# Second feed-forward product rebuilt as a seven-product Winograd scheme, with operands staged through DRAM and pools opened and closed by phase

A Trainium2 kernel in Tile, reviewed for correctness before it was run.

## The reference

~~~python
import jax, jax.numpy as jnp
from jax import lax
import numpy as np
D_MODEL = 2048
BATCH = 1
SEQ = 512
DEPTH = 1
CHUNK = 64
Q_BLOCK = 2 * CHUNK
POOL_WIDTH = D_MODEL // 2
POOL_WINDOWS = (2, 4, 8, 16)
POOL_GROUPS = len(POOL_WINDOWS)
POOL_GROUP_WIDTH = POOL_WIDTH // POOL_GROUPS
SB_WIDTH = D_MODEL - POOL_WIDTH
SB_HEAD_DIM = 128
SB_HEADS = SB_WIDTH // SB_HEAD_DIM
MIX_WIDTH = POOL_WIDTH + SB_WIDTH
IN_PROJ_WIDTH = POOL_WIDTH + 3 * SB_WIDTH
D_FF = 4 * D_MODEL
DEEPNORM_ALPHA = (2.0 * DEPTH) ** 0.25
DEEPNORM_BETA = (8.0 * DEPTH) ** -0.25
LN_EPS = 1e-5
kernel_name = "hybrid_pool_stickbreaking_deepnorm_block"
def layer_norm(x, g, b):
    xf = x.astype(jnp.float32)
    mu = jnp.mean(xf, axis=-1, keepdims=True)
    var = jnp.mean(jnp.square(xf - mu), axis=-1, keepdims=True)
    y = (xf - mu) * lax.rsqrt(var + LN_EPS)
    return (y * g.astype(jnp.float32) + b.astype(jnp.float32)).astype(x.dtype)
def multi_scale_pool(u, w_pool, pool_scale):
    b, s, _ = u.shape
    ug = u.reshape(b, s, POOL_GROUPS, POOL_GROUP_WIDTH).astype(jnp.float32)
    csum = jnp.concatenate(
        [jnp.zeros((b, 1, POOL_GROUPS, POOL_GROUP_WIDTH), jnp.float32),
         jnp.cumsum(ug, axis=1)], axis=1)
    t = jnp.arange(s, dtype=jnp.int32)
    windows = jnp.asarray(POOL_WINDOWS, dtype=jnp.int32)
    start = jnp.maximum(t[:, None] + 1 - windows[None, :], 0)
    count = (t[:, None] + 1 - start).astype(jnp.float32)
    group_idx = jnp.arange(POOL_GROUPS, dtype=jnp.int32)[None, :]
    c_start = csum[:, start, group_idx]
    mean = (csum[:, 1:] - c_start) / count[None, :, :, None]
    y = mean - ug
    y = jnp.einsum('bsgc,gcd->bsgd', y, w_pool.astype(jnp.float32))
    y = y * pool_scale.astype(jnp.float32)[None, None]
    return y.reshape(b, s, POOL_WIDTH).astype(u.dtype)
def stick_breaking_attention(q, k, v):
    b, s, h, dh = q.shape
    n_blocks = s // Q_BLOCK
    scale = 1.0 / np.sqrt(dh).astype(np.float32)
    qb = q.reshape(b, n_blocks, Q_BLOCK, h, dh).transpose(1, 0, 2, 3, 4)
    key_pos = jnp.arange(s, dtype=jnp.int32)
    def one_block(args):
        qi, i = args
        z = jnp.einsum('bqhd,bkhd->bhqk', qi, k).astype(jnp.float32) * scale
        q_pos = i * Q_BLOCK + jnp.arange(Q_BLOCK, dtype=jnp.int32)
        mask = (key_pos[None, :] < q_pos[:, None])[None, None]
        log_not = jnp.where(mask, jax.nn.log_sigmoid(-z), 0.0)
        after = lax.cumsum(log_not, axis=3, reverse=True) - log_not
        a = jnp.where(mask, jnp.exp(jax.nn.log_sigmoid(z) + after), 0.0)
        return jnp.einsum('bhqk,bkhd->bqhd', a.astype(v.dtype), v)
    out = lax.map(one_block, (qb, jnp.arange(n_blocks, dtype=jnp.int32)))
    return out.transpose(1, 0, 2, 3, 4).reshape(b, s, h * dh)
def setup_inputs(seed: int = 0) -> dict:
    key = jax.random.key(seed)
    ks = jax.random.split(key, 16)
    f32 = jnp.float32
    x = jax.random.normal(ks[0], (BATCH, SEQ, D_MODEL), f32)
    ln_in_g = 1.0 + 0.02 * jax.random.normal(ks[1], (D_MODEL,), f32)
    ln_in_b = 0.02 * jax.random.normal(ks[2], (D_MODEL,), f32)
    w_in = jax.random.normal(ks[3], (DEPTH, D_MODEL, IN_PROJ_WIDTH), f32) * D_MODEL ** -0.5
    w_pool = jax.random.normal(ks[4], (DEPTH, POOL_GROUPS, POOL_GROUP_WIDTH, POOL_GROUP_WIDTH), f32) * POOL_GROUP_WIDTH ** -0.5
    pool_scale = 1.0 + 0.02 * jax.random.normal(ks[5], (DEPTH, POOL_GROUPS, POOL_GROUP_WIDTH), f32)
    w_out = jax.random.normal(ks[6], (DEPTH, MIX_WIDTH, D_MODEL), f32) * (MIX_WIDTH ** -0.5 * DEEPNORM_BETA)
    ln1_g = 1.0 + 0.02 * jax.random.normal(ks[7], (DEPTH, D_MODEL), f32)
    ln1_b = 0.02 * jax.random.normal(ks[8], (DEPTH, D_MODEL), f32)
    w_ff1 = jax.random.normal(ks[9], (DEPTH, D_MODEL, D_FF), f32) * D_MODEL ** -0.5
    b_ff1 = 0.02 * jax.random.normal(ks[10], (DEPTH, D_FF), f32)
    w_ff2 = jax.random.normal(ks[11], (DEPTH, D_FF, D_MODEL), f32) * (D_FF ** -0.5 * DEEPNORM_BETA)
    b_ff2 = 0.02 * jax.random.normal(ks[12], (DEPTH, D_MODEL), f32)
    ln2_g = 1.0 + 0.02 * jax.random.normal(ks[13], (DEPTH, D_MODEL), f32)
    ln2_b = 0.02 * jax.random.normal(ks[14], (DEPTH, D_MODEL), f32)
    return {"x": x, "ln_in_g": ln_in_g, "ln_in_b": ln_in_b, "w_in": w_in,
            "w_pool": w_pool, "pool_scale": pool_scale, "w_out": w_out,
            "ln1_g": ln1_g, "ln1_b": ln1_b, "w_ff1": w_ff1, "b_ff1": b_ff1,
            "w_ff2": w_ff2, "b_ff2": b_ff2, "ln2_g": ln2_g, "ln2_b": ln2_b}
def reference(x, ln_in_g, ln_in_b, w_in, w_pool, pool_scale, w_out,
              ln1_g, ln1_b, w_ff1, b_ff1, w_ff2, b_ff2, ln2_g, ln2_b):
    b, s, _ = x.shape
    h = layer_norm(x, ln_in_g, ln_in_b)
    for layer in range(DEPTH):
        u = jnp.einsum('bsd,de->bse', h, w_in[layer])
        u_pool = u[..., :POOL_WIDTH]
        q, k, v = jnp.split(u[..., POOL_WIDTH:], 3, axis=-1)
        q = q.reshape(b, s, SB_HEADS, SB_HEAD_DIM)
        k = k.reshape(b, s, SB_HEADS, SB_HEAD_DIM)
        v = v.reshape(b, s, SB_HEADS, SB_HEAD_DIM)
        y_pool = multi_scale_pool(u_pool, w_pool[layer], pool_scale[layer])
        y_sb = stick_breaking_attention(q, k, v)
        mix = jnp.concatenate([y_pool, y_sb], axis=-1)
        mix = jnp.einsum('bse,ed->bsd', mix, w_out[layer])
        h = layer_norm(DEEPNORM_ALPHA * h + mix, ln1_g[layer], ln1_b[layer])
        f = jnp.einsum('bsd,df->bsf', h, w_ff1[layer]) + b_ff1[layer]
        f = jnp.square(jax.nn.relu(f))
        f = jnp.einsum('bsf,fd->bsd', f, w_ff2[layer]) + b_ff2[layer]
        h = layer_norm(DEEPNORM_ALPHA * h + f, ln2_g[layer], ln2_b[layer])
    return h
_drawn_inputs = setup_inputs
def setup_inputs(seed=0):
    import zlib
    import numpy as np
    out = dict(_drawn_inputs(seed))
    spreads = {}
    factors = {'pool_scale': 8.0,
     'ln1_g': 2.709,
     'ln1_b': 2.765,
     'b_ff1': 4.694,
     'b_ff2': 18.186,
     'ln2_g': 7.614,
     'ln2_b': 7.713,
     'ln_in_b': 6.111}
    for name, (base, spread) in spreads.items():
        noise = np.random.default_rng([zlib.crc32(name.encode()), seed]).standard_normal(out[name].shape)
        drawn = base * np.exp(spread * noise) if base else spread * noise
        out[name] = __import__('jax').numpy.asarray(drawn.astype(out[name].dtype))
    for name, factor in factors.items():
        out[name] = (out[name] * factor).astype(out[name].dtype)
    return out
~~~

## The kernel before

This version passed the check below.

~~~python
import math
from contextlib import ExitStack
import concourse.bass as bass
import concourse.tile as tile
from concourse import mybir
from concourse.masks import make_identity
from concourse._compat import with_exitstack
F32 = mybir.dt.float32
F32R = mybir.dt.float32r
AF = mybir.ActivationFunctionType
ALU = mybir.AluOpType
P = 128
N = 512
WINDOWS = (2, 4, 8, 16)
PAD = 16
EPS = 1e-5
ALPHA = 2.0 ** 0.25
@with_exitstack
def block_kernel(
    ctx: ExitStack,
    tc: tile.TileContext,
    vecs: bass.AP,
    x: bass.AP,
    ln_in_g: bass.AP,
    ln_in_b: bass.AP,
    w_in: bass.AP,
    w_pool: bass.AP,
    w_out: bass.AP,
    ln1_g: bass.AP,
    ln1_b: bass.AP,
    w_ff1: bass.AP,
    w_ff2: bass.AP,
    b_ff2: bass.AP,
    ln2_g: bass.AP,
    ln2_b: bass.AP,
    out: bass.AP,
):
    nc = tc.nc
    D = x.shape[2]
    S = x.shape[1]
    DFF = w_ff1.shape[2]
    KC = D // P
    NT = S // P
    NQ = D // N
    HEADS = 8
    PW = D // 2
    QK_SCALE = 1.0 / math.sqrt(P)
    x2 = x[0]
    out2 = out[0]
    w_in2, w_out2 = w_in[0], w_out[0]
    w1, w2 = w_ff1[0], w_ff2[0]
    const = ctx.enter_context(tc.tile_pool(name="const", bufs=1))
    slots = ctx.enter_context(tc.tile_pool(name="slots", bufs=1))
    wp = ctx.enter_context(tc.tile_pool(name="wp", bufs=2))
    tmp = ctx.enter_context(tc.tile_pool(name="tmp", bufs=2))
    small = ctx.enter_context(tc.tile_pool(name="small", bufs=2))
    ps_mm = ctx.enter_context(tc.tile_pool(name="ps_mm", bufs=5, space=bass.MemoryType.PSUM))
    ps_aux = ctx.enter_context(tc.tile_pool(name="ps_aux", bufs=3, space=bass.MemoryType.PSUM))
    def slot(i, name, dt=F32R):
        return slots.tile([P, N], dt, tag=f"s{i}", name=name)
    def mm_bank(name):
        return ps_mm.tile([P, N], F32, tag="mm", name=name)
    def aux_bank(name):
        return ps_aux.tile([P, N], F32, tag="aux", name=name)
    def f(ap):
        return ap.bitcast(F32)
    def after(ins, earlier):
        tc.add_manual_dep(ins.ins, earlier.ins.name, mybir.DependencyInfo(
            mybir.DependencyClass.Sync, mybir.DependencyReason.DATA), reason="whole bank")
    def big(i, name):
        return slots.tile([P, 4, N], F32R, tag=f"b{i}", name=name)
    def rows_tile(i, name, dt=F32):
        return slots.tile([P, NQ, N], dt, tag=f"y{i}", name=name)
    xt = [None] * NT
    def load_x(tb, cut=1):
        xt[tb] = rows_tile(tb, f"x_{tb}")
        rows = x2[tb * P:(tb + 1) * P, :].rearrange("p (q n) -> p q n", n=N)
        for q in range(0, NQ, NQ // cut):
            nc.sync.dma_start(xt[tb][:, q:q + NQ // cut, :], rows[:, q:q + NQ // cut, :])
    load_x(0, NQ)
    vecT = const.tile([P, vecs.shape[1]], F32, name="vecT")
    nc.scalar.dma_start(vecT, vecs)
    nc.scalar.preload_act_table(AF.Sqrt)
    load_x(1)
    ident = const.tile([P, P], F32, name="ident")
    make_identity(nc, ident)
    strict_f = tmp.tile([P, PAD + N], F32, tag="full", name="strict_f")[:, :P]
    nc.gpsimd.memset(strict_f, 1.0)
    nc.gpsimd.affine_select(out=strict_f, in_=strict_f, compare_op=ALU.is_gt, fill=0.0,
                            base=0, pattern=[[-1, P]], channel_multiplier=1)
    strict = const.tile([P, P], F32R, name="strict")
    nc.vector.tensor_copy(strict, strict_f)
    ones_f = tmp.tile([P, PAD + N], F32, tag="full", name="ones_f")[:, :P]
    nc.vector.memset(ones_f, 1.0)
    ones = const.tile([P, P], F32R, name="ones")
    nc.vector.tensor_copy(ones, ones_f)
    cmask = const.tile([P, 2 * P], F32, name="cmask")
    nc.gpsimd.memset(cmask, 1.0)
    nc.gpsimd.affine_select(out=cmask, in_=cmask, compare_op=ALU.is_gt, fill=0.0,
                            base=-P, pattern=[[1, 2 * P]], channel_multiplier=-1)
    inv_cnt = const.tile([P, PAD], F32, name="inv_cnt")
    for t in range(PAD):
        nc.gpsimd.memset(inv_cnt[:, t:t + 1], 1.0 / (t + 1))
    eps_t = const.tile([P, 1], F32, name="eps_t")
    nc.vector.memset(eps_t, EPS)
    g_in = vecT[:, 0:KC]
    b_in = vecT[:, KC:2 * KC]
    g_1 = vecT[:, 2 * KC:3 * KC]
    b_1 = vecT[:, 3 * KC:4 * KC]
    p_sc = vecT[:, 4 * KC:4 * KC + 8]
    NF = DFF // P
    b_f1 = vecT[:, 4 * KC + 8:4 * KC + 8 + NF]
    def row_stats(t, name, keep, earlier=None):
        st = small.tile([P, NQ, 6], F32, name=f"st_{name}", tag="st")
        for q in range(NQ):
            bn = nc.vector.bn_stats(st[:, q, :], t[:, q, :])
            if earlier:
                after(bn, earlier)
        return finish_stats(st, name, keep)
    def finish_stats(st, name, keep):
        mv = keep.tile([P, 2], F32, name=f"mv_{name}", tag=f"mv_{name}")
        nc.vector.bn_aggr(mv, st.rearrange("p a b -> p (a b)"))
        v = small.tile([P, 1], F32, name=f"v_{name}", tag="v")
        nc.vector.tensor_scalar_add(v, mv[:, 1:2], EPS)
        sd = small.tile([P, 1], F32, name=f"sd_{name}", tag="sd")
        nc.scalar.activation(sd, mv[:, 1:2], AF.Sqrt, bias=eps_t)
        r = small.tile([P, 1], F32, name=f"r_{name}", tag="r")
        nc.vector.reciprocal(r, sd)
        a = small.tile([P, 1], F32, name=f"a_{name}", tag="a")
        nc.vector.tensor_scalar(a, r, v, r, op0=ALU.mult, op1=ALU.mult)
        nc.vector.tensor_scalar(a, a, -0.5, 1.5, op0=ALU.mult, op1=ALU.add)
        rs = keep.tile([P, 1], F32, name=f"rs_{name}", tag=f"rs_{name}")
        nc.vector.tensor_tensor(rs, r, a, op=ALU.mult)
        return mv[:, 0:1], rs
    GK = 2
    def parts_of(raw, name):
        wh, wl = [], []
        for i in range(GK):
            h = wp.tile([P, N], F32R, tag="wh", bufs=4, name=f"wh_{name}_{i}")
            l = wp.tile([P, N], F32R, tag="wl", bufs=4, name=f"wl_{name}_{i}")
            nc.scalar.copy(h, raw[:, i, :])
            nc.vector.tensor_tensor(l, raw[:, i, :], f(h), op=ALU.subtract)
            wh.append(h)
            wl.append(l)
        return wh, wl
    def weights(src, name):
        raw = wp.tile([P, GK, N], F32, tag="raw", bufs=3, name=f"raw_{name}")
        with tc.high_priority(offset=600):
            nc.sync.dma_start(raw, src)
            return parts_of(raw, name)
    def product(src_of, kcs, xh, xl, names, stationary_w, beside=None):
        banks = [mm_bank(n) for n in names]
        for g in range(0, len(kcs), GK):
            wh, wl = weights(src_of(g), f"{names[0]}_{g}")
            for i in range(GK):
                kc = kcs[g + i]
                first, last = g + i == 0, g + i == len(kcs) - 1
                for j, bank in enumerate(banks):
                    js = slice(j * P, (j + 1) * P)
                    if stationary_w:
                        ops = ((wh[i][:, js], xh[kc]), (wh[i][:, js], xl[kc]), (wl[i][:, js], xh[kc]))
                    else:
                        ops = ((xh[kc][:, js], wh[i]), (xh[kc][:, js], wl[i]), (xl[kc][:, js], wh[i]))
                    for n, (a, b) in enumerate(ops):
                        mm = nc.tensor.matmul(bank, a, b, start=first and n == 0, stop=last and n == 2)
            if beside:
                beside(g // GK, mm)
        return banks
    def cols(w, c0, order=None):
        def src_of(g):
            k0 = (order[g] if order else g) * P
            return w[k0:k0 + GK * P, c0:c0 + N].rearrange("(c p) n -> p c n", p=P)
        return src_of
    def split_from(bank, hi, lo, scale=1.0):
        nc.scalar.activation(hi, bank, AF.Copy, scale=scale)
        nc.vector.scalar_tensor_tensor(lo, bank, scale, f(hi), op0=ALU.mult, op1=ALU.subtract)
    all_kc = list(range(KC))
    def resident(src_of, kcs, dst, name, hi_copy=None, lo_eng=None, between=(), spare=False):
        for g in range(0, len(kcs), GK):
            if spare and 6 <= g < 14:
                raw = [wp.tile([P, N], F32, tag=t, bufs=4, name=f"raw_{name}_{g}_{t}") for t in ("wh", "wl")]
                for i in range(GK):
                    nc.sync.dma_start(raw[i], src_of(g)[:, i, :])
            else:
                raw = wp.tile([P, GK, N], F32, tag="raw", bufs=3, name=f"raw_{name}_{g}")
                nc.sync.dma_start(raw, src_of(g))
                if spare:
                    raw = [raw[:, i, :] for i in range(GK)]
            if g in between:
                load_x(between[g])
            for i, (h, l, r) in enumerate(dst(g, raw)):
                (hi_copy(g + i) if hi_copy else nc.scalar.copy)(h, r)
                (lo_eng or nc.vector).tensor_tensor(l, r, f(h), op=ALU.subtract)
    def each(base, his, los, name):
        def dst(g, raw):
            for i in range(GK):
                his[g + i] = slot(base + 2 * (g + i), f"{name}h{g + i}")
                los[g + i] = slot(base + 2 * (g + i) + 1, f"{name}l{g + i}")
                yield his[g + i], los[g + i], raw[i] if isinstance(raw, list) else raw[:, i, :]
        return dst
    vh, vl = [None] * 2, [None] * 2
    def v_tiles(half):
        vh[half] = rows_tile(2 * half, f"vh{half}", F32R)
        vl[half] = rows_tile(2 * half + 1, f"vl{half}", F32R)
    def v_out(half, tb, bank):
        split_from(bank, vh[half][:, tb, :], vl[half][:, tb, :])
    def v_block(half):
        banks = product(cols(w_in2, PW + 2 * PW + half * N), all_kc, hTh, hTl,
                        [f"v{half}_{tb}" for tb in range(NT)], False)
        v_tiles(half)
        for tb, bank in enumerate(banks):
            v_out(half, tb, bank)
    def rows_first(bank, tb, xh, xl, wh, wl, kcs, earlier=None):
        ts_ = slice(tb * P, (tb + 1) * P)
        last = len(kcs) - 1
        for n, kc in enumerate(kcs):
            nc.tensor.matmul(bank, xh[kc][:, ts_], wh[n], start=n == 0, stop=False)
            nc.tensor.matmul(bank, xl[kc][:, ts_], wh[n], start=False, stop=False)
        for n, kc in enumerate(kcs):
            mm = nc.tensor.matmul(bank, xh[kc][:, ts_], wl[n], start=False, stop=n == last)
            if earlier and n == 6:
                after(mm, earlier)
    def three(bank, a, b, first, last):
        (ah, al), (bh, bl) = a, b
        for n, (l, r) in enumerate(((ah, bh), (ah, bl), (al, bh))):
            mm = nc.tensor.matmul(bank, l, r, start=first and n == 0, stop=last and n == 2)
        return mm
    hTh_t = [big(g, f"hTh{g}") for g in range(4)]
    hTl_t = [big(4 + g, f"hTl{g}") for g in range(4)]
    hTh = [hTh_t[kc // 4][:, kc % 4, :] for kc in range(KC)]
    hTl = [hTl_t[kc // 4][:, kc % 4, :] for kc in range(KC)]
    stats0 = []
    wvh, wvl = [None] * KC, [None] * KC
    v0_banks = []
    done = []
    turned = [[] for _ in range(NT)]
    def norm_in(tb):
        mu, rs = row_stats(xt[tb], f"in{tb}", const, done[min(2 * tb - 1, NQ - 1)] if tb else None)
        done.clear()
        stats0.append((mu, rs))
        ts_ = slice(tb * P, (tb + 1) * P)
        for q in range(NQ):
            xq = xt[tb][:, q, :]
            nc.vector.tensor_scalar(xq, xq, mu, rs, op0=ALU.subtract, op1=ALU.mult)
            pt = aux_bank(f"pt{tb}_{q}").rearrange("p (c t) -> p c t", t=P)
            full = (tmp.tile([P, N], F32, tag="w", bufs=3, name=f"full{tb}_{q}") if q % 2 else
                    tmp.tile([P, PAD + N], F32, tag="full", name=f"full{tb}_{q}")[:, :N]).rearrange(
                "p (c t) -> p c t", t=P)
            for c in range(4):
                kc = 4 * q + c
                tr = nc.tensor.transpose(pt[:, c, :], xq[:, c * P:(c + 1) * P], ident)
            turned[tb].append(tr)
            for c in range(4):
                kc = 4 * q + c
                after(nc.scalar.activation(full[:, c, :], pt[:, c, :], AF.Identity,
                                           scale=g_in[:, kc:kc + 1], bias=b_in[:, kc:kc + 1]), tr)
            nc.vector.tensor_copy(hTh_t[q][:, :, ts_], full)
            done.append(nc.vector.tensor_tensor(hTl_t[q][:, :, ts_], full, f(hTh_t[q][:, :, ts_]), op=ALU.subtract))
    norm_in(0)
    resident(cols(w_in2, 3 * PW), all_kc, each(32, wvh, wvl, "wv"), "wv",
             lambda c: nc.vector.tensor_copy if c == 0 or c % 2 else nc.scalar.copy,
             nc.gpsimd,
             {8: 2, 14: 3}, True)
    norm_in(1)
    for tb in range(NT):
        if 2 <= tb + 1 < NT:
            norm_in(tb + 1)
        bank = mm_bank(f"v0_{tb}")
        rows_first(bank, tb, hTh, hTl, wvh, wvl, all_kc,
                   turned[tb + 1][2] if 2 <= tb + 1 < NT else None)
        v0_banks.append(bank)
    v_tiles(0)
    for tb, bank in enumerate(v0_banks):
        v_out(0, tb, bank)
    mixh, mixl = [None] * KC, [None] * KC
    def qk_src(pair):
        def src_of(g):
            k0 = g * P
            return [w_in2[k0:k0 + GK * P, PW + o + pair * 256:PW + o + pair * 256 + 256].rearrange(
                "(c p) n -> p c n", p=P) for o in (0, PW)]
        return src_of
    def qk_block(pair):
        names = [f"qk{pair}_{j}" for j in range(4)]
        banks = [mm_bank(n) for n in names]
        for g in range(0, KC, GK):
            raw = wp.tile([P, GK, N], F32, tag="raw", bufs=3, name=f"raw_qk{pair}_{g}")
            with tc.high_priority(offset=600):
                for o, s in enumerate(qk_src(pair)(g)):
                    nc.sync.dma_start(raw[:, :, o * 256:(o + 1) * 256], s)
                wh, wl = parts_of(raw, f"qk{pair}_{g}")
            for i in range(GK):
                kc = g + i
                for j, bank in enumerate(banks):
                    js = slice(j * P, (j + 1) * P)
                    ops = ((wh[i][:, js], hTh[kc]), (wh[i][:, js], hTl[kc]), (wl[i][:, js], hTh[kc]))
                    for n, (a, b) in enumerate(ops):
                        nc.tensor.matmul(bank, a, b, start=kc == 0 and n == 0, stop=kc == KC - 1 and n == 2)
        parts = []
        for j, bank in enumerate(banks):
            h = slot(48 + 2 * j, f"qkh{pair}_{j}")
            l = slot(48 + 2 * j + 1, f"qkl{pair}_{j}")
            split_from(bank, h, l, QK_SCALE if j < 2 else 1.0)
            parts.append((h, l))
        return parts
    GROUPS = (((0, 0, 512, 0),), ((1, 128, 384, 0),), ((2, 256, 256, 0), (3, 256, 256, 256)))
    where = {kb: (gi, t0, n, o) for gi, group in enumerate(GROUPS) for kb, t0, n, o in group}
    def sums_after(head, sph, spl, ls):
        l1, l2 = ls[1], ls[2]
        nc.vector.tensor_tensor(l2[:, :256], l2[:, :256], l2[:, 256:], op=ALU.add)
        nc.vector.tensor_tensor(l1[:, P:], l1[:, P:], l2[:, :256], op=ALU.add)
        if head == 7:
            t2, t1l = slot(49, f"t2_{head}"), slot(48, f"t1l{head}")[:, :384]
        else:
            t2 = tmp.tile([P, PAD + N], F32R, tag="full", name=f"t2_{head}")
            t1l = tmp.tile([P, PAD + N], F32R, tag="u", bufs=2, name=f"t1l{head}")[:, :384]
        t2h, t2l = t2[:, :256], t2[:, 256:512]
        t1h = slot(62, f"t1h{head}")[:, :384]
        for h, lo, t in ((t2h, t2l, l2[:, :256]), (t1h, t1l, l1)):
            nc.scalar.copy(h, t)
            nc.vector.tensor_tensor(lo, t, f(h), op=ALU.subtract)
        later = {0: (t1h, t1l, 384), 1: (t2h, t2l, 256), 2: (sph[2][:, 256:], spl[2][:, 256:], 256)}
        sums = []
        for gi, group in enumerate(GROUPS):
            e = aux_bank(f"e{head}_{gi}")
            for kb, t0, n, o in reversed(group):
                nc.tensor.matmul(e[:, o:o + n], strict, sph[gi][:, o:o + n], start=True, stop=False)
                nc.tensor.matmul(e[:, o:o + n], strict, spl[gi][:, o:o + n], start=False, stop=kb == 3)
                if kb < 3:
                    th, tl, n2 = later[kb]
                    nc.tensor.matmul(e[:, o + n - n2:o + n], ones, th, start=False, stop=False)
                    nc.tensor.matmul(e[:, o + n - n2:o + n], ones, tl, start=False, stop=True)
            sums.append(e)
        return sums
    def l_tile(gi, name, head):
        if gi == 2 and head == 7:
            return slot(52, name, F32)
        if gi < 2:
            return slot(62 + gi, name, F32)
        return tmp.tile([P, PAD + N], F32, tag="full", name=name)[:, :N]
    def attention(head, qp, kp):
        half, hh = head // 4, head % 4
        sph, spl, ws, zs, ls = [], [], [], [], []
        for gi, group in enumerate(GROUPS):
            width = group[-1][2] + group[-1][3]
            z = aux_bank(f"z{head}_{gi}")
            for kb, t0, n, o in group:
                ks = slice(kb * P, (kb + 1) * P)
                mm = three(z[:, o:o + n], (kp[0][:, ks], kp[1][:, ks]),
                           (qp[0][:, t0:t0 + n], qp[1][:, t0:t0 + n]), True, True)
            zs.append(z[:, :width])
        for gi, zz in enumerate(zs):
            l = l_tile(gi, f"l{head}_{gi}", head)[:, :zz.shape[1]]
            after(nc.scalar.activation(l, zz, AF.Abs), mm)
            ls.append(l)
        for l in ls:
            ex = nc.scalar.activation(l, l, AF.Exp, scale=-1.0)
        for l in ls:
            after(nc.scalar.activation(l, l, AF.Ln, bias=1.0), ex)
        for gi, group in enumerate(GROUPS):
            zz, l = zs[gi], ls[gi]
            width = zz.shape[1]
            w = tmp.tile([P, N], F32, tag="w", bufs=3, name=f"w{head}_{gi}")[:, :width]
            nc.vector.scalar_tensor_tensor(w, zz, 0.0, l, op0=ALU.min, op1=ALU.subtract)
            nc.vector.scalar_tensor_tensor(l, zz, 0.0, l, op0=ALU.max, op1=ALU.add)
            for kb, t0, n, o in group:
                d = kb * P - t0 + P
                m = slice(o, o + d)
                nc.vector.tensor_tensor(l[:, m], l[:, m], cmask[:, 2 * P - d:], op=ALU.mult)
            h = slot(56 + 2 * gi, f"sph{head}_{gi}")[:, :width]
            lo = slot(57 + 2 * gi, f"spl{head}_{gi}")[:, :width]
            nc.scalar.copy(h, l)
            nc.vector.tensor_tensor(lo, l, f(h), op=ALU.subtract)
            sph.append(h)
            spl.append(lo)
            ws.append(w)
        sums = sums_after(head, sph, spl, ls)
        ah, al = [], []
        for gi, group in enumerate(GROUPS):
            width = group[-1][2] + group[-1][3]
            w = ws[gi]
            nc.vector.tensor_tensor(w, w, sums[gi][:, :width], op=ALU.subtract)
            nc.scalar.activation(w, w, AF.Exp)
            for kb, t0, n, o in group:
                d = kb * P - t0 + P
                m = slice(o, o + d)
                nc.vector.tensor_tensor(w[:, m], w[:, m], cmask[:, 2 * P - d:], op=ALU.mult)
            h = slot(56 + 2 * gi, f"ah{head}_{gi}")[:, :width]
            lo = slot(57 + 2 * gi, f"al{head}_{gi}")[:, :width]
            nc.scalar.copy(h, w)
            nc.vector.tensor_tensor(lo, w, f(h), op=ALU.subtract)
            ah.append(h)
            al.append(lo)
        o_ps = aux_bank(f"o{head}")
        for kb in range(NT):
            gi, t0, n, o = where[kb]
            hs = slice(hh * P, (hh + 1) * P)
            three(o_ps[:, t0:t0 + n], (vh[half][:, kb, hs], vl[half][:, kb, hs]),
                  (ah[gi][:, o:o + n], al[gi][:, o:o + n]), kb == 0, kb == NT - 1)
        c = 8 + head
        mixh[c] = slot(32 + 2 * head, f"mixh{c}")
        mixl[c] = slot(33 + 2 * head, f"mixl{c}")
        split_from(o_ps, mixh[c], mixl[c])
    def pool_block(half):
        banks = product(cols(w_in2, half * N), all_kc, hTh, hTl,
                        [f"p{half}_{j}" for j in range(4)], True)
        yh, yl = [], []
        for j, bank in enumerate(banks):
            win = WINDOWS[half * 2 + j // 2]
            u = tmp.tile([P, PAD + N], F32, tag="u", bufs=2, name=f"u{half}_{j}")
            nc.vector.memset(u[:, :PAD], 0.0)
            nc.scalar.copy(u[:, PAD:], bank)
            s, k, lo0 = u, 1, 0
            while k < win:
                nxt = tmp.tile([P, PAD + N], F32, tag="full", name=f"s{half}_{j}_{k}")
                lo1 = lo0 + k
                nc.vector.tensor_tensor(nxt[:, lo1:], s[:, lo1:], s[:, lo1 - k:PAD + N - k], op=ALU.add)
                s, k, lo0 = nxt, 2 * k, lo1
            y = u[:, PAD:]
            nc.vector.scalar_tensor_tensor(y[:, win:], s[:, PAD + win:], 1.0 / win, y[:, win:],
                                           op0=ALU.mult, op1=ALU.subtract)
            nc.vector.tensor_tensor(s[:, PAD:PAD + win], s[:, PAD:PAD + win], inv_cnt[:, :win], op=ALU.mult)
            nc.vector.tensor_tensor(y[:, :win], s[:, PAD:PAD + win], y[:, :win], op=ALU.subtract)
            if j == 0:
                yh_t = rows_tile(0, f"yh{half}", F32R)
                yl_t = rows_tile(1, f"yl{half}", F32R)
            h, l = yh_t[:, j, :], yl_t[:, j, :]
            nc.scalar.copy(h, y)
            nc.vector.tensor_tensor(l, y, f(h), op=ALU.subtract)
            yh.append(h)
            yl.append(l)
        for gg in range(2):
            g = half * 2 + gg
            raw = tmp.tile([P, 2, 256], F32, tag="w", bufs=3, name=f"rawp{g}")
            nc.sync.dma_start(raw, w_pool[0, g].rearrange("(c p) n -> p c n", p=P))
            if gg == 0:
                wph = slots.tile([P, 4, N], F32R, tag="y2", name=f"wph{half}")
                wpl = slots.tile([P, 4, N], F32R, tag="y3", name=f"wpl{half}")
            wh = wph[:, gg, :].rearrange("p (c n) -> p c n", c=2)
            wl = wpl[:, gg, :].rearrange("p (c n) -> p c n", c=2)
            nc.scalar.copy(wh, raw)
            nc.vector.tensor_tensor(wl, raw, f(wh), op=ALU.subtract)
            for m in range(2):
                pp = aux_bank(f"pp{g}_{m}")
                ms = slice(m * P, (m + 1) * P)
                for cc in range(2):
                    three(pp, (wh[:, cc, ms], wl[:, cc, ms]), (yh[gg * 2 + cc], yl[gg * 2 + cc]),
                          cc == 0, cc == 1)
                c = g * 2 + m
                mixh[c] = slot(48 + 2 * c, f"mixh{c}")
                mixl[c] = slot(49 + 2 * c, f"mixl{c}")
                sc = p_sc[:, c:c + 1]
                nc.scalar.activation(mixh[c], pp, AF.Copy, scale=sc)
                nc.vector.scalar_tensor_tensor(mixl[c], pp, sc, f(mixh[c]), op0=ALU.mult, op1=ALU.subtract)
    for half in range(2):
        if half:
            v_block(half)
        for pair in (2 * half, 2 * half + 1):
            parts = qk_block(pair)
            for i in range(2):
                attention(2 * pair + i, parts[i], parts[2 + i])
    pool_block(0)
    pool_block(1)
    acc_t = [rows_tile(tb, f"acc{tb}") for tb in range(NT)]
    acc = [[acc_t[tb][:, q, :] for q in range(NQ)] for tb in range(NT)]
    st1 = [small.tile([P, NQ, 6], F32, name=f"st1_{tb}", tag=f"st1_{tb}", bufs=1) for tb in range(NT)]
    order = list(range(8, 16)) + list(range(8))
    def residual(tb, q, bank):
        a = acc[tb][q]
        nc.vector.scalar_tensor_tensor(a, a, ALPHA, bank, op0=ALU.mult, op1=ALU.add)
        nc.vector.bn_stats(st1[tb][:, q, :], a)
    gin = {}
    def normed(q, tb, step, mm):
        if not (tb or step):
            gin[q] = [tmp.tile([P, N], F32, tag="w", bufs=3, name=f"{n}in{q}") for n in "gb"]
            nc.sync.dma_start(gin[q][0], ln_in_g[q * N:(q + 1) * N].partition_broadcast(P))
            nc.sync.dma_start(gin[q][1], ln_in_b[q * N:(q + 1) * N].partition_broadcast(P))
        a = acc[tb][q]
        mu, rs = stats0[tb]
        if not step:
            nc.sync.dma_start(a, x2[tb * P:(tb + 1) * P, q * N:(q + 1) * N])
            after(nc.vector.scalar_tensor_tensor(a, a, mu, gin[q][0], op0=ALU.subtract, op1=ALU.mult), mm)
        else:
            after(nc.vector.scalar_tensor_tensor(a, a, rs, gin[q][1], op0=ALU.mult, op1=ALU.add), mm)
    def beside_first(i, mm):
        if i >= 4:
            for step in range(2):
                normed(0, i - 4, step, mm)
    for q in range(NQ - 1):
        banks = product(cols(w_out2, q * N, order), order, mixh, mixl, [f"o{q}_{tb}" for tb in range(NT)], False,
                        beside_first if q == 0 else
                        lambda i, mm: normed(q, i // 2, i % 2, mm))
        for tb, bank in enumerate(banks):
            residual(tb, q, bank)
    woh_t, wol_t = [None] * 4, [None] * 4
    def wo_dst(g, raw):
        if g % 4 == 0:
            woh_t[g // 4] = big(g // 4, f"woh{g // 4}")
            wol_t[g // 4] = big(4 + g // 4, f"wol{g // 4}")
        c = g % 4
        yield woh_t[g // 4][:, c:c + GK, :], wol_t[g // 4][:, c:c + GK, :], raw
    resident(cols(w_out2, (NQ - 1) * N, order), all_kc, wo_dst, "wo")
    w1h, w1l = [None] * KC, [None] * KC
    h1h_t, h1l_t = [None] * 4, [None] * 4
    def half_out(tbs, beside=None):
        banks = [mm_bank(f"o3_{tb}") for tb in tbs]
        for n, kc in enumerate(order):
            for tb, bank in zip(tbs, banks):
                ts_ = slice(tb * P, (tb + 1) * P)
                mm = three(bank, (mixh[kc][:, ts_], mixl[kc][:, ts_]),
                           (woh_t[n // 4][:, n % 4, :], wol_t[n // 4][:, n % 4, :]), n == 0, n == KC - 1)
            if beside and n % 2:
                beside(n // 2, mm)
        for tb, bank in zip(tbs, banks):
            residual(tb, NQ - 1, bank)
    def half_norm(tbs):
        st = [finish_stats(st1[tb], f"n1{tb}", const) for tb in tbs]
        t0 = tbs[0] * P
        for q in range(NQ):
            for tb, (mu, rs) in zip(tbs, st):
                nc.vector.tensor_scalar(acc[tb][q], acc[tb][q], mu, rs, op0=ALU.subtract, op1=ALU.mult)
            if h1h_t[q] is None:
                h1h_t[q] = big(q, f"h1h{q}")
                h1l_t[q] = big(4 + q, f"h1l{q}")
            for c2 in range(0, 4, 2):
                pt = aux_bank(f"pu{t0}_{q}_{c2}").rearrange("p (c t) -> p c t", t=2 * P)
                full = tmp.tile([P, PAD + N], F32, tag="full", name=f"fu{t0}_{q}_{c2}")[:, :N].rearrange(
                    "p (c t) -> p c t", t=2 * P)
                for c in range(2):
                    kc = 4 * q + c2 + c
                    for i, tb in enumerate(tbs):
                        tr = nc.tensor.transpose(pt[:, c, i * P:(i + 1) * P],
                                                 acc[tb][q][:, (c2 + c) * P:(c2 + c + 1) * P], ident)
                for c in range(2):
                    kc = 4 * q + c2 + c
                    after(nc.scalar.activation(full[:, c, :], pt[:, c, :], AF.Identity,
                                               scale=g_1[:, kc:kc + 1], bias=b_1[:, kc:kc + 1]), tr)
                h = h1h_t[q][:, c2:c2 + 2, t0:t0 + 2 * P]
                nc.vector.tensor_copy(h, full)
                nc.vector.tensor_tensor(h1l_t[q][:, c2:c2 + 2, t0:t0 + 2 * P], full, f(h), op=ALU.subtract)
    half_out((0, 1), lambda i, mm: normed(NQ - 1, i // 2, i % 2, mm))
    half_norm((0, 1))
    half_out((2, 3))
    resident(cols(w1, 0), all_kc, each(32, w1h, w1l, "w1"), "w1")
    half_norm((2, 3))
    h1h = [h1h_t[kc // 4][:, kc % 4, :] for kc in range(KC)]
    h1l = [h1l_t[kc // 4][:, kc % 4, :] for kc in range(KC)]
    banks0 = [mm_bank(f"f0_0_{j}") for j in range(4)]
    for t0 in (0, 2 * P):
        ts_ = slice(t0, t0 + 2 * P)
        for kc in range(KC):
            for j, bank in enumerate(banks0):
                js = slice(j * P, (j + 1) * P)
                three(bank[:, ts_], (w1h[kc][:, js], w1l[kc][:, js]), (h1h[kc][:, ts_], h1l[kc][:, ts_]),
                      kc == 0, kc == KC - 1)
    for q in range(NQ):
        gb = tmp.tile([P, N], F32, tag="w", bufs=3, name=f"g1_{q}")
        bb = tmp.tile([P, N], F32, tag="w", bufs=3, name=f"b1_{q}")
        b2 = tmp.tile([P, N], F32, tag="w", bufs=3, name=f"b2_{q}")
        for t, vec in ((gb, ln1_g[0]), (bb, ln1_b[0]), (b2, b_ff2[0])):
            nc.sync.dma_start(t, vec[q * N:(q + 1) * N].partition_broadcast(P))
        nc.vector.scalar_tensor_tensor(b2, bb, ALPHA, b2, op0=ALU.mult, op1=ALU.add)
        for tb in range(NT):
            a = acc[tb][q]
            nc.vector.scalar_tensor_tensor(a, a, ALPHA, gb, op0=ALU.mult, op1=ALU.mult)
            nc.vector.tensor_tensor(a, a, b2, op=ALU.add)
    FS = 8
    NS = NF // FS
    def ff1(s):
        fh, fl = [], []
        base = 32 + (s % 2) * 16
        for blk in range(FS // 4):
            c0 = (s * FS + blk * 4) * P
            if s == 0 and blk == 0:
                banks = banks0
            else:
                banks = product(cols(w1, c0), all_kc, h1h, h1l,
                                [f"f{s}_{blk}_{j}" for j in range(4)], True)
            for j, bank in enumerate(banks):
                i = blk * 4 + j
                ch = s * FS + i
                r = tmp.tile([P, PAD + N], F32, tag="full", name=f"r{s}_{i}")[:, :N]
                nc.scalar.activation(r, bank, AF.Relu, bias=b_f1[:, ch:ch + 1])
                h = slot(base + 2 * i, f"fh{s}_{i}")
                l = slot(base + 2 * i + 1, f"fl{s}_{i}")
                nc.scalar.activation(h, r, AF.Square)
                nc.vector.tensor_tensor(r, r, r, op=ALU.mult)
                nc.vector.tensor_tensor(l, r, f(h), op=ALU.subtract)
                fh.append(h)
                fl.append(l)
        return fh, fl
    def w2_cols(s, q):
        def src_of(g):
            k0 = (s * FS + g) * P
            return w2[k0:k0 + GK * P, q * N:(q + 1) * N].rearrange("(c p) n -> p c n", p=P)
        return src_of
    def ff2(s, fh, fl, qs):
        for q in qs:
            banks = product(w2_cols(s, q), list(range(FS)), fh, fl, [f"g{s}_{q}_{tb}" for tb in range(NT)], False)
            for tb, bank in enumerate(banks):
                nc.vector.tensor_tensor(acc[tb][q], acc[tb][q], bank, op=ALU.add)
    prev = ff1(0)
    for s in range(NS - 1):
        nxt = ff1(s + 1)
        ff2(s, *prev, range(NQ))
        prev = nxt
    s = NS - 1
    fh, fl = prev
    ff2(s, fh, fl, (0, 1))
    w2h, w2l = {}, {}
    def w2_dst(q):
        def dst(g, raw):
            k = (q, g // 4)
            if g % 4 == 0:
                n = (q - 2) * 2 + g // 4
                w2h[k] = big(n, f"w2h{q}_{g}")
                w2l[k] = big(4 + n, f"w2l{q}_{g}")
            c = g % 4
            yield w2h[k][:, c:c + GK, :], w2l[k][:, c:c + GK, :], raw
        return dst
    def bcast(vec, q, name, base):
        t = slot(base, name, F32)
        nc.sync.dma_start(t, vec[q * N:(q + 1) * N].partition_broadcast(P))
        return t
    for q in (2, 3):
        resident(w2_cols(s, q), list(range(FS)), w2_dst(q), f"w2_{q}")
    g2 = [bcast(ln2_g[0], q, f"g2_{q}", 32 + q) for q in range(NQ)]
    b2 = [bcast(ln2_b[0], q, f"bb2_{q}", 36 + q) for q in range(NQ)]
    for tb in range(NT):
        st = small.tile([P, NQ, 6], F32, name=f"st2_{tb}", tag="st")
        for q in range(2):
            nc.vector.bn_stats(st[:, q, :], acc[tb][q])
        for q in (2, 3):
            bank = mm_bank(f"g{s}_{q}_{tb}")
            rows_first(bank, tb, fh, fl, [w2h[q, k // 4][:, k % 4, :] for k in range(FS)],
                       [w2l[q, k // 4][:, k % 4, :] for k in range(FS)], list(range(FS)))
            nc.vector.tensor_tensor(acc[tb][q], acc[tb][q], bank, op=ALU.add)
            nc.vector.bn_stats(st[:, q, :], acc[tb][q])
        mu, rs = finish_stats(st, f"n2{tb}", const)
        for q in range(NQ):
            a = acc[tb][q]
            nc.vector.scalar_tensor_tensor(a, a, mu, g2[q], op0=ALU.subtract, op1=ALU.mult)
            nc.vector.scalar_tensor_tensor(a, a, rs, b2[q], op0=ALU.mult, op1=ALU.add)
            nc.sync.dma_start(out2[tb * P:(tb + 1) * P, q * N:(q + 1) * N], a)
_INS = ['x', 'ln_in_g', 'ln_in_b', 'w_in', 'w_pool', 'w_out', 'ln1_g', 'ln1_b',
        'w_ff1', 'w_ff2', 'b_ff2', 'ln2_g', 'ln2_b']
_VECS = ['ln_in_g', 'ln_in_b', 'ln1_g', 'ln1_b', 'pool_scale', 'b_ff1']
_OUTS = [((1, 512, 2048), 'float32')]
def kernel(**inputs):
    import numpy as _np
    import concourse.bacc as _bacc
    import concourse.tile as _tile
    from concourse import mybir as _mybir
    from concourse.bass_utils import run_bass_kernel_spmd as _run
    nc = _bacc.Bacc("TRN2", target_bir_lowering=False, num_devices=1)
    arrays, args = {}, []
    given = {name: _np.asarray(inputs[name]) for name in _INS}
    vecs = _np.concatenate([_np.asarray(inputs[name]).reshape(-1, P) for name in _VECS]).T
    for name, a in [('vecs', vecs), *given.items()]:
        a = _np.ascontiguousarray(a)
        arrays[f"in_{name}_dram"] = a
        args.append(nc.dram_tensor(f"in_{name}_dram", a.shape, _mybir.dt.from_np(a.dtype), kind="ExternalInput").ap())
    for i, (shape, dtype) in enumerate(_OUTS):
        dt = _mybir.dt.from_np(_np.dtype(dtype))
        args.append(nc.dram_tensor(f"out_{i}_dram", shape, dt, kind="ExternalOutput").ap())
    with _tile.TileContext(nc, schedule_with_timeline_sim=True) as tc:
        block_kernel(tc, *args)
    r = _run(nc, [arrays], core_ids=[0])
    got = tuple(r.results[0][f"out_{i}_dram"] for i in range(len(_OUTS)))
    return got[0]
~~~

## The change

The second feed-forward matmul is computed with Winograd's variant of Strassen's algorithm, so each 2×2 block needs seven products instead of eight. The first half forms the squared activations and their sums S1 to S4, splits each into float32r high and low parts, and stores them in DRAM scratch. The second half reloads four blocks of operands at a time, forms the weight-side sums on the fly, chains products in PSUM and adds them into the resident rows. Pools are scoped by phase so that the late phase reuses the SBUF and PSUM of the early one, and the final norm of the first two row blocks overlaps the last product.

~~~diff
--- before.py
+++ after.py
@@ -48,15 +48,23 @@
     x2 = x[0]
     out2 = out[0]
     w_in2, w_out2 = w_in[0], w_out[0]
     w1, w2 = w_ff1[0], w_ff2[0]
-    const = ctx.enter_context(tc.tile_pool(name="const", bufs=1))
-    slots = ctx.enter_context(tc.tile_pool(name="slots", bufs=1))
-    wp = ctx.enter_context(tc.tile_pool(name="wp", bufs=2))
-    tmp = ctx.enter_context(tc.tile_pool(name="tmp", bufs=2))
-    small = ctx.enter_context(tc.tile_pool(name="small", bufs=2))
-    ps_mm = ctx.enter_context(tc.tile_pool(name="ps_mm", bufs=5, space=bass.MemoryType.PSUM))
-    ps_aux = ctx.enter_context(tc.tile_pool(name="ps_aux", bufs=3, space=bass.MemoryType.PSUM))
+    def pool(stack, name, bufs, **kw):
+        return stack.enter_context(tc.tile_pool(name=name, bufs=bufs, reuse_waits="tile", **kw))
+    PSUM = bass.MemoryType.PSUM
+    const = pool(ctx, "const", 1)
+    small = pool(ctx, "small", 2)
+    rows = pool(ctx, "rows", 1)
+    scratch = ctx.enter_context(tc.tile_pool(name="scratch", bufs=1, space=bass.MemoryType.DRAM))
+    early = ctx.enter_context(ExitStack())
+    wide = pool(early, "wide", 1)
+    wp = pool(early, "wp", 2)
+    tmp = pool(early, "tmp", 2)
+    ps_mm = pool(early, "ps_mm", 5, space=PSUM)
+    ps_aux = pool(early, "ps_aux", 3, space=PSUM)
+    mixing = early.enter_context(ExitStack())
+    slots = pool(mixing, "slots", 1)
     def slot(i, name, dt=F32R):
         return slots.tile([P, N], dt, tag=f"s{i}", name=name)
     def mm_bank(name):
         return ps_mm.tile([P, N], F32, tag="mm", name=name)
@@ -67,11 +75,11 @@
     def after(ins, earlier):
         tc.add_manual_dep(ins.ins, earlier.ins.name, mybir.DependencyInfo(
             mybir.DependencyClass.Sync, mybir.DependencyReason.DATA), reason="whole bank")
     def big(i, name):
-        return slots.tile([P, 4, N], F32R, tag=f"b{i}", name=name)
+        return wide.tile([P, 4, N], F32R, tag=f"b{i}", name=name)
     def rows_tile(i, name, dt=F32):
-        return slots.tile([P, NQ, N], dt, tag=f"y{i}", name=name)
+        return rows.tile([P, NQ, N], dt, tag=f"y{i}", name=name)
     xt = [None] * NT
     def load_x(tb, cut=1):
         xt[tb] = rows_tile(tb, f"x_{tb}")
         rows = x2[tb * P:(tb + 1) * P, :].rearrange("p (q n) -> p q n", n=N)
@@ -219,12 +227,12 @@
         for n, kc in enumerate(kcs):
             mm = nc.tensor.matmul(bank, xh[kc][:, ts_], wl[n], start=False, stop=n == last)
             if earlier and n == 6:
                 after(mm, earlier)
-    def three(bank, a, b, first, last):
+    def three(bank, a, b, first, last, free=False):
         (ah, al), (bh, bl) = a, b
         for n, (l, r) in enumerate(((ah, bh), (ah, bl), (al, bh))):
-            mm = nc.tensor.matmul(bank, l, r, start=first and n == 0, stop=last and n == 2)
+            mm = nc.tensor.matmul(bank, l, r, start=first and n == 0, stop=last and n == 2, skip_group_check=free)
         return mm
     hTh_t = [big(g, f"hTh{g}") for g in range(4)]
     hTl_t = [big(4 + g, f"hTl{g}") for g in range(4)]
     hTh = [hTh_t[kc // 4][:, kc % 4, :] for kc in range(KC)]
@@ -432,10 +440,10 @@
             g = half * 2 + gg
             raw = tmp.tile([P, 2, 256], F32, tag="w", bufs=3, name=f"rawp{g}")
             nc.sync.dma_start(raw, w_pool[0, g].rearrange("(c p) n -> p c n", p=P))
             if gg == 0:
-                wph = slots.tile([P, 4, N], F32R, tag="y2", name=f"wph{half}")
-                wpl = slots.tile([P, 4, N], F32R, tag="y3", name=f"wpl{half}")
+                wph = rows.tile([P, 4, N], F32R, tag="y2", name=f"wph{half}")
+                wpl = rows.tile([P, 4, N], F32R, tag="y3", name=f"wpl{half}")
             wh = wph[:, gg, :].rearrange("p (c n) -> p c n", c=2)
             wl = wpl[:, gg, :].rearrange("p (c n) -> p c n", c=2)
             nc.scalar.copy(wh, raw)
             nc.vector.tensor_tensor(wl, raw, f(wh), op=ALU.subtract)
@@ -562,86 +570,165 @@
         for tb in range(NT):
             a = acc[tb][q]
             nc.vector.scalar_tensor_tensor(a, a, ALPHA, gb, op0=ALU.mult, op1=ALU.mult)
             nc.vector.tensor_tensor(a, a, b2, op=ALU.add)
-    FS = 8
-    NS = NF // FS
-    def ff1(s):
-        fh, fl = [], []
-        base = 32 + (s % 2) * 16
-        for blk in range(FS // 4):
-            c0 = (s * FS + blk * 4) * P
-            if s == 0 and blk == 0:
-                banks = banks0
-            else:
-                banks = product(cols(w1, c0), all_kc, h1h, h1l,
-                                [f"f{s}_{blk}_{j}" for j in range(4)], True)
-            for j, bank in enumerate(banks):
-                i = blk * 4 + j
-                ch = s * FS + i
-                r = tmp.tile([P, PAD + N], F32, tag="full", name=f"r{s}_{i}")[:, :N]
-                nc.scalar.activation(r, bank, AF.Relu, bias=b_f1[:, ch:ch + 1])
-                h = slot(base + 2 * i, f"fh{s}_{i}")
-                l = slot(base + 2 * i + 1, f"fl{s}_{i}")
-                nc.scalar.activation(h, r, AF.Square)
-                nc.vector.tensor_tensor(r, r, r, op=ALU.mult)
-                nc.vector.tensor_tensor(l, r, f(h), op=ALU.subtract)
-                fh.append(h)
-                fl.append(l)
-        return fh, fl
-    def w2_cols(s, q):
-        def src_of(g):
-            k0 = (s * FS + g) * P
-            return w2[k0:k0 + GK * P, q * N:(q + 1) * N].rearrange("(c p) n -> p c n", p=P)
-        return src_of
-    def ff2(s, fh, fl, qs):
-        for q in qs:
-            banks = product(w2_cols(s, q), list(range(FS)), fh, fl, [f"g{s}_{q}_{tb}" for tb in range(NT)], False)
-            for tb, bank in enumerate(banks):
-                nc.vector.tensor_tensor(acc[tb][q], acc[tb][q], bank, op=ALU.add)
-    prev = ff1(0)
-    for s in range(NS - 1):
-        nxt = ff1(s + 1)
-        ff2(s, *prev, range(NQ))
-        prev = nxt
-    s = NS - 1
-    fh, fl = prev
-    ff2(s, fh, fl, (0, 1))
-    w2h, w2l = {}, {}
-    def w2_dst(q):
-        def dst(g, raw):
-            k = (q, g // 4)
-            if g % 4 == 0:
-                n = (q - 2) * 2 + g // 4
-                w2h[k] = big(n, f"w2h{q}_{g}")
-                w2l[k] = big(4 + n, f"w2l{q}_{g}")
-            c = g % 4
-            yield w2h[k][:, c:c + GK, :], w2l[k][:, c:c + GK, :], raw
-        return dst
-    def bcast(vec, q, name, base):
-        t = slot(base, name, F32)
-        nc.sync.dma_start(t, vec[q * N:(q + 1) * N].partition_broadcast(P))
-        return t
-    for q in (2, 3):
-        resident(w2_cols(s, q), list(range(FS)), w2_dst(q), f"w2_{q}")
-    g2 = [bcast(ln2_g[0], q, f"g2_{q}", 32 + q) for q in range(NQ)]
-    b2 = [bcast(ln2_b[0], q, f"bb2_{q}", 36 + q) for q in range(NQ)]
-    for tb in range(NT):
+    mixing.close()
+    staging = early.enter_context(ExitStack())
+    stage = pool(staging, "stage", 1)
+    H2 = 2 * P
+    BLOCKS = NF // 4
+    PER = 4
+    NS = BLOCKS // PER
+    OPS = 7
+    fh_d = [scratch.tile([OPS, P, PER, N], F32, name=f"fh_d{s}") for s in range(NS)]
+    fl_d = [scratch.tile([OPS, P, PER, N], F32, name=f"fl_d{s}") for s in range(NS)]
+    def operands(b, banks):
+        g = stage.tile([P, OPS + 1, 2, H2], F32, tag="g", name=f"g{b}")
+        for j, bank in enumerate(banks):
+            r = tmp.tile([P, PAD + N], F32, tag="full", name=f"r{b}_{j}")[:, :N]
+            nc.scalar.activation(r, bank, AF.Relu, bias=b_f1[:, 4 * b + j:4 * b + j + 1])
+            r = r.rearrange("p (h t) -> p h t", h=2)
+            at = g[:, 0:8:7, j, :] if j < 2 else g[:, 1:3, j - 2, :]
+            nc.vector.tensor_tensor(at, r, r, op=ALU.mult)
+        a11, a12, a22, s1, s2, s3, s4, a21 = (g[:, o] for o in range(OPS + 1))
+        for o, x, y, op in ((s1, a21, a22, ALU.add), (s2, s1, a11, ALU.subtract),
+                            (s3, a11, a21, ALU.subtract), (s4, a12, s2, ALU.subtract)):
+            nc.vector.tensor_tensor(o, x, y, op=op)
+        full = g[:, :OPS].rearrange("p o i t -> p o (i t)")
+        h = stage.tile([P, OPS, N], F32R, tag="h", name=f"fh{b}")
+        l = stage.tile([P, OPS, N], F32R, tag="l", name=f"fl{b}")
+        nc.scalar.copy(h, full)
+        nc.vector.tensor_tensor(l, full, f(h), op=ALU.subtract)
+        for d, t in ((fh_d, h), (fl_d, l)):
+            nc.sync.dma_start(d[b // PER][:, :, b % PER, :].rearrange("o p n -> p o n"), f(t))
+    for b in range(BLOCKS):
+        operands(b, banks0 if b == 0 else product(cols(w1, b * N), all_kc, h1h, h1l,
+                                                  [f"f{b}_{j}" for j in range(4)], True))
+    staging.close()
+    early.close()
+    late = ctx.enter_context(ExitStack())
+    left = pool(late, "left", 1)
+    right = pool(late, "right", 1)
+    ps = pool(late, "ps", 4, space=PSUM)
+    def load_ops(s):
+        opnd = []
+        for o in range(OPS):
+            both = []
+            for d, n in ((fh_d, "h"), (fl_d, "l")):
+                t = left.tile([P, PER, 2, H2], F32R, tag=f"o{o}{n}", name=f"o{o}{n}{s}")
+                nc.sync.dma_start(f(t), d[s][o].rearrange("p u (i t) -> p u i t", i=2))
+                both.append(t)
+            opnd.append(both)
+        return opnd
+    def w2_unit(b, half, q, name):
+        k0 = b * N + half * H2
+        raw = right.tile([P, 2, N], F32, tag="raw", bufs=5, name=name)
+        nc.sync.dma_start(raw, w2[k0:k0 + H2, q * N:(q + 1) * N].rearrange("(c p) n -> p c n", p=P))
+        return raw
+    def parts(t, name):
+        h = right.tile([P, 2, N], F32R, tag="th", bufs=3, name=f"th_{name}")
+        l = right.tile([P, 2, N], F32R, tag="tl", bufs=3, name=f"tl_{name}")
+        nc.scalar.copy(h, t)
+        nc.vector.tensor_tensor(l, t, f(h), op=ALU.subtract)
+        return h, l
+    def times(banks, op, u, w, first, last):
+        (ah, al), (wh, wl) = op, w
+        for i in range(2):
+            for t, bank in enumerate(banks):
+                ts_ = slice(t * P, (t + 1) * P)
+                three(bank, (ah[:, u, i, ts_], al[:, u, i, ts_]), (wh[:, i, :], wl[:, i, :]),
+                      first and i == 0, last and i == 1, True)
+    def accumulate(banks, tb0, q):
+        for t, bank in enumerate(banks):
+            nc.vector.tensor_tensor(acc[tb0 + t][q], acc[tb0 + t][q], bank, op=ALU.add)
+    def pair(name, tag):
+        return [ps.tile([P, N], F32, tag=tag, name=f"{name}_{t}") for t in range(2)]
+    def columns(s, n, opnd, end=False):
+        A11, A12, A22, S1, S2, S3, S4 = opnd
+        x, v, w = (pair(f"{a}{s}_{n}", b) for a, b in (("x", "x"), ("v", "v"), ("w", "v")))
+        ahead = lambda: tc.high_priority(offset=400)
+        chain = []
+        for u in range(PER):
+            b, e = s * PER + u, (u == 0, u == PER - 1)
+            with ahead():
+                b11 = w2_unit(b, 0, n, f"b11_{s}_{n}_{u}")
+                b12 = w2_unit(b, 0, n + 2, f"b12_{s}_{n}_{u}")
+                p1 = parts(b11, f"1_{s}_{n}_{u}")
+                c = right.tile([P, 2, N], F32, tag=f"c{u}", name=f"c_{s}_{n}_{u}")
+                nc.vector.tensor_tensor(c, b12, b11, op=ALU.subtract)
+                p5 = parts(c, f"5_{s}_{n}_{u}")
+            chain.append(c)
+            times(x, A11, u, p1, *e)
+            times(v, S1, u, p5, *e)
+        accumulate(x, 0, n)
+        accumulate(v, 2, n + 2)
+        for u in range(PER):
+            b, e = s * PER + u, (False, u == PER - 1)
+            with ahead():
+                b22 = w2_unit(b, 1, n + 2, f"b22_{s}_{n}_{u}")
+                c = chain[u]
+                nc.vector.tensor_tensor(c, b22, c, op=ALU.subtract)
+                p6 = parts(c, f"6_{s}_{n}_{u}")
+                p3 = parts(b22, f"3_{s}_{n}_{u}")
+            times(x, S2, u, p6, *e)
+            times(v, S4, u, p3, *e)
+        accumulate(x, 0, n + 2)
+        accumulate(v, 0, n + 2)
+        for u in range(PER):
+            b, e = s * PER + u, (False, u == PER - 1)
+            with ahead():
+                b22 = w2_unit(b, 1, n + 2, f"b22b_{s}_{n}_{u}")
+                b12 = w2_unit(b, 0, n + 2, f"b12b_{s}_{n}_{u}")
+                nc.vector.tensor_tensor(b22, b22, b12, op=ALU.subtract)
+                p7 = parts(b22, f"7_{s}_{n}_{u}")
+            times(x, S3, u, p7, *e)
+        accumulate(x, 2, n + 2)
+        p4s = []
+        for u in range(PER):
+            b = s * PER + u
+            with ahead():
+                b21 = w2_unit(b, 1, n, f"b21_{s}_{n}_{u}")
+                p2 = parts(b21, f"2_{s}_{n}_{u}")
+                c = chain[u]
+                nc.vector.tensor_tensor(c, b21, c, op=ALU.subtract)
+                if not end:
+                    p4 = parts(c, f"4_{s}_{n}_{u}")
+            times(w, A12, u, p2, u == 0, u == PER - 1)
+            if not end:
+                times(x, A22, u, p4, False, u == PER - 1)
+        accumulate(w, 0, n)
+        if end:
+            between()
+            for u in range(PER):
+                with ahead():
+                    p4 = parts(chain[u], f"4_{s}_{n}_{u}")
+                times(x, A22, u, p4, False, u == PER - 1)
+        accumulate(x, 2, n)
+    g2, b2 = [], []
+    def norm_out(tb):
         st = small.tile([P, NQ, 6], F32, name=f"st2_{tb}", tag="st")
-        for q in range(2):
-            nc.vector.bn_stats(st[:, q, :], acc[tb][q])
-        for q in (2, 3):
-            bank = mm_bank(f"g{s}_{q}_{tb}")
-            rows_first(bank, tb, fh, fl, [w2h[q, k // 4][:, k % 4, :] for k in range(FS)],
-                       [w2l[q, k // 4][:, k % 4, :] for k in range(FS)], list(range(FS)))
-            nc.vector.tensor_tensor(acc[tb][q], acc[tb][q], bank, op=ALU.add)
+        for q in range(NQ):
             nc.vector.bn_stats(st[:, q, :], acc[tb][q])
         mu, rs = finish_stats(st, f"n2{tb}", const)
         for q in range(NQ):
             a = acc[tb][q]
             nc.vector.scalar_tensor_tensor(a, a, mu, g2[q], op0=ALU.subtract, op1=ALU.mult)
             nc.vector.scalar_tensor_tensor(a, a, rs, b2[q], op0=ALU.mult, op1=ALU.add)
             nc.sync.dma_start(out2[tb * P:(tb + 1) * P, q * N:(q + 1) * N], a)
+    def between():
+        for o, vec, to in ((0, ln2_g[0], g2), (4, ln2_b[0], b2)):
+            t = left.tile([P, NQ, N], F32, tag=f"o{o}h", name=f"ln2_{o}")
+            for q in range(NQ):
+                nc.sync.dma_start(t[:, q, :], vec[q * N:(q + 1) * N].partition_broadcast(P))
+                to.append(t[:, q, :])
+        for tb in range(2):
+            norm_out(tb)
+    for s in range(NS):
+        opnd = load_ops(s)
+        for n in range(2):
+            columns(s, n, opnd, s == NS - 1 and n == 1)
+    for tb in (2, 3):
+        norm_out(tb)
 _INS = ['x', 'ln_in_g', 'ln_in_b', 'w_in', 'w_pool', 'w_out', 'ln1_g', 'ln1_b',
         'w_ff1', 'w_ff2', 'b_ff2', 'ln2_g', 'ln2_b']
 _VECS = ['ln_in_g', 'ln_in_b', 'ln1_g', 'ln1_b', 'pool_scale', 'b_ff1']
 _OUTS = [((1, 512, 2048), 'float32')]
~~~

## The check

The check is the build for the chip, then a run in the instruction-level simulator with its race detector on. The run must end, and the outputs must be finite and agree with the reference within bounds. The ways it can end:

A. it passes
B. a data race: two accesses to the same memory (SBUF, PSUM or DRAM) that nothing orders, a PSUM bank conflict among them
C. a semaphore race: a wait that different increments can meet, or an increment or clear that is not ordered with a wait and can change what the wait sees
D. deadlock or hang: instructions wait on each other for ever, whether the build finds the cycle, the simulator stops, or the run times out
E. NaN or inf turns up in an output or on the way
F. wrong values: finite, but they differ from the reference by more than the check allows
G. a read of memory that was never written or still holds another tile's data, or an access out of bounds
H. the build refuses the kernel: no space, an operand or instruction that the hardware rules do not allow, or a check of the builder such as low-precision accumulation
I. the chip stops the program with an error

## The review, before the run

**Algebra.** `operands` places A11 and A21 through `g[:, 0:8:7, j, :]` (indices 0 and 7) and A12 and A22 through `1:3`. S1 to S4 then match Winograd. In `columns`, `c` becomes T1, then T2, then B21−T2 = −T4.
- x runs P1, +P6, +P7, −P4; v is P5+P3; w is P2.
- The targets are C11 = P1+P2, C12 = U2+P5+P3, C22 = P5+U3 and C21 = U3−P4. All are correct.
- Rows `b*N + half*H2` of `w2` match features 4b+j, and the bias column `4 * b + j` matches too.

**PSUM.** The early pools hold 5+3 banks and close first. `ps` holds tags x and v at 4 each, so 8 banks. Every tile is a whole bank.
- Only the first matmul of x, v or w has `start`. Later ones add onto bits still set, as the Trainium skill's "PSUM — Partial Sum Buffer" describes.
- Each `accumulate` read of x but the last sits between matmuls on the same tile, so Tile orders both sides. `skip_group_check` covers the reopened group.

**Slots and deadlock.** For each tag, the tile `bufs` places earlier has its last access earlier in the code:
- `raw` (5), `th`/`tl` (3) and `c{u}` (1);
- `o{o}h` (1), where A11 and S2 are finished before `between()` reuses o0h and o4h;
- x and v (4 each).

No cycle appears.

**DRAM scratch.** Four blocks fill each `fh_d[s]`; `load_ops` reads it afterwards through tracked tiles. All of `g` is written before it is read. Each scratch tile has its own name.

**Early norm.** When `between()` runs, rows 0 and 1 have received C11 and C12 for both n. Only rows 2 and 3 still await P4.

**Numerics.** The sums enlarge magnitudes a few times. The three-term split keeps the error near fp32, so this is low risk.

**SBUF space in the late phase.** Bytes per partition:
- `rows`: 4 × 8192 = 32768.
- `left`: 14 tags × 4·2·256·4 = 114688.
- `right`: raw 5×4096, th 3×4096, tl 3×4096, c 4×4096 = 61440.

These come to 208896. The Trainium skill's "SBUF — State Buffer" gives 224 KiB less 16 KiB of descriptor scratch, about 208 KiB or 212992 bytes. That leaves 4096 for `const` and `small`.

`const` holds vecT 544, ident, strict and ones 1536, cmask 1024, and inv_cnt 64, which is 3168. It also holds eps and 24 `mv_`/`rs_` tiles. With slots padded to 32 bytes these 25 take 800, giving 3968. `small` holds st 2×96, v/sd/r/a 8×32, and four st1 of 96, giving 832. Together they need 4800, so the total is 213696, about 704 bytes over.

The same count for the version before gives 4800+163840+28672+14592 = 211904, which fits. The stage phase is far below the limit. Without the padding the late phase would be 212820 and would just fit, so the margin is thin either way. One `raw` buffer fewer would settle it.

**Second doubt.** `nc.sync.dma_start(f(t), d[s][o]...)` fills a float32r matmul operand through an F32 view. The bytes were already rounded, so values are right. The view also avoids the cast that the skill's "DMA: Bandwidth & Descriptors" reserves for SWDGE. A build check that wants a float32r producer would still refuse it. Until now even `ones` went through `tensor_copy` into an F32R tile.

**Least trusted:** the late `left` plus `right` budget, above all `tag="raw", bufs=5`.

Chances: A 0.36, B 0.03, C 0.01, D 0.04, E 0.01, F 0.04, G 0.02, H 0.48, I 0.01.

Forecast: H

## The result

The version was refused by the build.

~~~text
ValueError: Not enough space for pool "right" with 60 kb per partition, max_allocated=0 in MemoryType.SB. There was 59.15625 kb per partition left
  Pool allocated at kernel.py:53
  line 753, in kernel: block_kernel(tc, *args)
~~~

## The repair

A later version passed the same check. Against the failing version:

~~~diff
--- before.py
+++ after.py
@@ -96,17 +96,17 @@
     nc.gpsimd.memset(strict_f, 1.0)
     nc.gpsimd.affine_select(out=strict_f, in_=strict_f, compare_op=ALU.is_gt, fill=0.0,
                             base=0, pattern=[[-1, P]], channel_multiplier=1)
-    strict = const.tile([P, P], F32R, name="strict")
+    strict = slots.tile([P, P], F32R, name="strict")
     nc.vector.tensor_copy(strict, strict_f)
     ones_f = tmp.tile([P, PAD + N], F32, tag="full", name="ones_f")[:, :P]
     nc.vector.memset(ones_f, 1.0)
-    ones = const.tile([P, P], F32R, name="ones")
+    ones = slots.tile([P, P], F32R, name="ones")
     nc.vector.tensor_copy(ones, ones_f)
-    cmask = const.tile([P, 2 * P], F32, name="cmask")
+    cmask = slots.tile([P, 2 * P], F32, name="cmask")
     nc.gpsimd.memset(cmask, 1.0)
     nc.gpsimd.affine_select(out=cmask, in_=cmask, compare_op=ALU.is_gt, fill=0.0,
                             base=-P, pattern=[[1, 2 * P]], channel_multiplier=-1)
-    inv_cnt = const.tile([P, PAD], F32, name="inv_cnt")
+    inv_cnt = slots.tile([P, PAD], F32, name="inv_cnt")
     for t in range(PAD):
         nc.gpsimd.memset(inv_cnt[:, t:t + 1], 1.0 / (t + 1))
     eps_t = const.tile([P, 1], F32, name="eps_t")
~~~

## Which parts matter

Each of these was run through the same check:

- only the part of the repair at lines 99 to 99 (from `strict = const.tile([P, P], F32R, name="strict")`) of the failing version: was refused by the build, as before
- only the part of the repair at lines 103 to 105 (from `ones = const.tile([P, P], F32R, name="ones")`) of the failing version: passed the check
- only the part of the repair at lines 109 to 109 (from `inv_cnt = const.tile([P, PAD], F32, name="inv_cnt")`) of the failing version: was refused by the build, as before

## Why

The pools that are open together in the last phase need more SBUF per partition than there is. The pool refused is the one opened by `right = pool(late, "right", 1)`. The message gives `kernel.py:53` because every SBUF and PSUM pool is opened through the helper `pool`, so the pool name is the useful part of it.

**What `right` asks for.** It needs `raw` 5 × 4096, `th` 3 × 4096, `tl` 3 × 4096 and `c0` to `c3` 4 × 4096 bytes. That is 15 × 4096 = 61440 bytes, the 60 kb of the message.

**What was left.** 59.15625 kb is 60576 bytes, so the pool is 864 bytes short. `left` holds 14 tags of 8192 bytes, 114688 in all. `rows` holds 4 × 8192 = 32768. Against the 208 KiB (212992 bytes) that the review cites, 212992 − 60576 − 114688 − 32768 leaves 4960 bytes already taken, most of which falls to `const` and `small`.

**Why `const` matters.** `const` stays open to the end of the kernel. It still holds `strict` (512 bytes), `ones` (512), `cmask` (1024) and `inv_cnt` (64). After the setup, `strict`, `ones` and `cmask` are read only in `attention` and `sums_after`, and `inv_cnt` only in `pool_block`. All of these are called before `mixing.close()`. The change scoped the large buffers by phase but left these four in a pool that outlives their last reader.

**The repair.** It moves the four tiles into `slots`, which `mixing.close()` ends before `left` and `right` are opened. The runs of parts fit the 864-byte shortage:
- `strict` alone frees 512 bytes: refused.
- `inv_cnt` alone frees 64 bytes: refused.
- Lines 103 to 105, `ones` and `cmask`, free 1536 bytes: passed, with 672 to spare.

So `ones` and `cmask` together are sufficient. `strict` and `inv_cnt` only add margin: the whole repair frees 2112 bytes and leaves 1248. `cmask` alone frees 1024 bytes and by this arithmetic would do; not run.

This is a cure. The tiles keep their contents and their readers, and only their lifetime becomes shorter. The early phase is no larger, since `const` and `slots` are both open there and the bytes merely change pool.

**Not settled.** Counting tiles gives 4800 bytes for `const` and `small`, against 4960 implied by the message. The missing 160 bytes may be tiles or constants not counted, or a capacity slightly below 212992. Cutting `raw` from 5 buffers to 4 would free 4096 bytes; not run.

## On a chip

The build stops before there is a program, so nothing reaches a chip. The limit reflects real memory: by the SBUF size quoted in the review, 224 KiB less 16 KiB of descriptor scratch leaves about 208 KiB. What harm going past it would do is not shown.

## The review in hindsight

The review forecast H and named the right place, "the late `left` plus `right` budget". The deciding step was to add the pools open together in the late phase: 208896 bytes for `rows`, `left` and `right`, plus what `const` and `small` keep. The difference from 212992 came out negative.

Its figure was "about 704 bytes over", while the message gives 864. The 160 bytes in between do not appear in its tile count. The hedge "Without the padding the late phase would be 212820 and would just fit" stands beside an H of 0.48.

It pointed at `tag="raw", bufs=5` as the thing to cut. It did list `strict`, `ones`, `cmask` and `inv_cnt` inside `const`, but did not ask whether anything after `mixing.close()` reads them. That question leads to the repair that was run.

Its second doubt, the DMA into a float32r tile through `f(t)`, did not hold. The repaired version keeps that line and passed.

## What to carry to other kernels

When a change opens and closes pools by phase, add up the bytes per partition of every pool open at once in each phase, including the pools that live to the end. For each tile in a long-lived pool, find its last reader: a constant used only in an early phase belongs in that phase's pool. When the sum lands within about 1 KiB of the limit, count the small padded tiles too and leave room, because here a count by hand came out 160 bytes below what the build implied.
